# A change to a kernel

A Trainium2 kernel in Tile. Each change is traced through the code before it is run; then its result is given, and at the end why.

## The inputs

From the reference program:

~~~python
D_MODEL = 2048
BATCH = 1
SEQ = 256
DEPTH = 2
D_MIX = D_MODEL
HEAD_DIM = 64
ATTN_WIDTH = D_MIX // 2
N_Q_HEADS = ATTN_WIDTH // HEAD_DIM
N_KV_HEADS = max(1, N_Q_HEADS // 8)
KV_WIDTH = N_KV_HEADS * HEAD_DIM
WINDOW = 128
ATTN_BLOCK = 128
SSM_WIDTH = D_MIX // 4
SSM_GROUP = 16
SSM_GROUPS = SSM_WIDTH // SSM_GROUP
SSM_STATE = 64
DT_MIN = 1e-3
DT_MAX = 1e-1
GMLP_WIDTH = D_MIX - ATTN_WIDTH - SSM_WIDTH
GMLP_CHUNK = 128
GMLP_HEAD = 128
GMLP_GROUPS = GMLP_WIDTH // GMLP_HEAD
D_IN_PROJ = ATTN_WIDTH + 2 * KV_WIDTH + SSM_WIDTH + 2 * GMLP_WIDTH
D_FF = -(-8 * D_MODEL // (3 * 256)) * 256
EPS = 1e-5
kernel_name = "hybrid_parallel_heads_s5_gmlp_swa"
_first_inputs = setup_inputs
_narrow_inputs = setup_inputs
~~~

The reference program's inputs, by name, type and shape:

~~~text
x: float32 [1, 256, 2048]
norm_mix: float32 [2, 2048]
w_in: float32 [2, 2048, 2816]
attn_sinks: float32 [2, 16]
ssm_lam_re: float32 [2, 32, 64]
ssm_lam_im: float32 [2, 32, 64]
ssm_log_dt: float32 [2, 32]
ssm_b_re: float32 [2, 32, 64, 16]
ssm_b_im: float32 [2, 32, 64, 16]
ssm_c_re: float32 [2, 32, 16, 64]
ssm_c_im: float32 [2, 32, 16, 64]
ssm_d: float32 [2, 512]
ssm_w_glu: float32 [2, 512, 512]
gmlp_ln_g: float32 [2, 512]
gmlp_ln_b: float32 [2, 512]
gmlp_w_s: float32 [2, 4, 128, 128]
gmlp_b_s: float32 [2, 4, 128]
out_norm_attn: float32 [2, 1024]
out_norm_ssm: float32 [2, 512]
out_norm_gmlp: float32 [2, 512]
w_out: float32 [2, 2048, 2048]
norm_ffn: float32 [2, 2048]
w_gate: float32 [2, 2048, 5632]
w_up: float32 [2, 2048, 5632]
w_down: float32 [2, 5632, 2048]
norm_final: float32 [2048]
~~~

## The kernel

This version passes the check below. Parts that the changes do not touch are left out, as marked.

~~~python
import contextlib
import math
import numpy as np
import concourse.bass as bass
import concourse.tile as tile
from concourse import bacc, mybir
from concourse.bass_utils import run_bass_kernel_spmd
F32 = mybir.dt.float32
F32R = mybir.dt.float32r
AF = mybir.ActivationFunctionType
ALU = mybir.AluOpType
L = 2
D = 2048
KD = D // 128
DFF = 5632
NFF = DFF // 512
NIN = 2816
EPS = 1e-5
NEG = -3.0e38
MAGIC = 12582912.0
TWO_PI = 2.0 * math.pi
C1 = 6.28125
C2 = float((np.array([TWO_PI - C1], np.float32).view(np.uint32) & np.uint32(0xFFFFF000)).view(np.float32)[0])
C3 = float(np.float32(TWO_PI - C1 - C2))
SIN_SCALE = TWO_PI * (1.0 - 4e-7)
PERM = np.array([4 * (p % 32) + p // 32 for p in range(128)])
FF_SETS = [[0, 1, 2, 3], [4, 5, 6, 7], [8, 9, 10]]
C_K, C_V, C_U, C_ZU, C_ZV = 1024, 1152, 1280, 1792, 2304
def out_tiles():
    order = [(0, 0), (0, 1), (1, 0), (1, 1), None, (0, 3), (1, 3), (0, 2), (1, 2)]
    order += [(2, k) for k in (0, 1, 3, 2)] + [(3, k) for k in (0, 1, 3, 2)]
    return order
def down_parts(s):
    n = len(s)
    if n > 3:
        return [(c, range(n)) for c in range(4)]
    return [(0, range(n - 1)), (1, range(n - 1)), (0, [n - 1]), (1, [n - 1]), (2, range(n)), (3, range(n))]
def stream_plan():
    plan = []
    for l in range(L):
        for c in (0, C_K, 512, C_U, C_ZV, C_ZU):
            w = 256 if c == C_K else 512
            plan += [("w_in", l, k, c, w) for k in range(w // 128)]
        for t in out_tiles():
            plan += [("ssm_w_glu", l, 0, 0, 512)] if t is None else [("w_out", l, t[1], 512 * t[0], 512)]
        for s in FF_SETS:
            for c in s:
                plan += [("w_gate", l, k, 512 * c, 512) for k in range(4)]
                plan += [("w_up", l, k, 512 * c, 512) for k in range(4)]
            for n, part in down_parts(s):
                plan += [("w_down", l, s[i], 512 * n, 512) for i in part]
    return plan
def pack_weights(arrs):
    plan = stream_plan()
    out = np.empty((len(plan), 2, 128, 1024), np.float32)
    for i, (name, l, k, c, w) in enumerate(plan):
        kt = 2048 // w
        blk = arrs[name][l][k * kt * 128:(k + 1) * kt * 128, c:c + w]
        out[i] = blk.reshape(2, kt // 2, 128, w).transpose(0, 2, 1, 3).reshape(2, 128, 1024)
    return out.reshape(-1, 128, 1024)
def cols(a):
    return np.ascontiguousarray(a.reshape(a.shape[0], -1, 128).transpose(2, 0, 1))
def layout(arrs):
    f = np.float32
# ... lines 65 to 88 left out
    def state(a):
        return a.reshape(L, 16, 2, 64).transpose(2, 3, 0, 1).reshape(128, L * 16)
    ldt = np.broadcast_to(arrs["ssm_log_dt"][:, :, None], (L, 32, 64))
    m["prm"] = np.ascontiguousarray(
        np.stack([state(arrs["ssm_lam_re"]), state(arrs["ssm_lam_im"]), state(ldt)], 1))
    def pairs(a):
        return a.reshape(L, 16, 2, 64, 16).transpose(2, 3, 0, 1, 4).reshape(128, L, 4, 4, 16)
    bc = [pairs(arrs["ssm_b_re"]), pairs(arrs["ssm_b_im"]),
          pairs(arrs["ssm_c_re"].swapaxes(2, 3)), pairs(arrs["ssm_c_im"].swapaxes(2, 3))]
    m["bc"] = np.ascontiguousarray(
        np.stack(bc, 0).transpose(2, 3, 1, 0, 4, 5).reshape(L, 4, 128, 256))
    return m
class Split:
    def __init__(self, parts):
        self.parts = parts
    def _at(self, i, k0, k1):
        hi, lo, base = self.parts[k0 // 8 if len(self.parts) > 1 else 0]
        return (hi, lo)[i][:, k0 - base:k1 - base]
    def hi(self, k0, k1):
        return self._at(0, k0, k1)
    def lo(self, k0, k1):
        return self._at(1, k0, k1)
class Homes:
    TAGS = (
        (),
        ('whi', 'wlo'),
        ('xh', 'xl', 'ya', 'yb'),
        ('stash', 'S', 'U4', 'st', 'wst', 'v', 'bb'),
    )
    def __init__(self, pools):
        self.home = {t: p for ts, p in zip(self.TAGS, pools) for t in ts}
        self.rest = pools[0]
    def tile(self, shape, dtype, tag, name, bufs=1):
        return self.home.get(tag, self.rest).tile(shape, dtype, tag=tag, name=name, bufs=bufs)
class Builder:
    def __init__(self, nc, tc, pools, dr):
        self.nc, self.tc, self.dr = nc, tc, dr
        self.const, self.work, self.ps, self.dram = pools
        self.tasks = []
        self.prep_busy = False
        self.used = {}
        self.plan = stream_plan()
    NRAW, NH = 5, 4
    FINE = 3
    LEAD_HI, LEAD_LO = 3, 2
    def stream_init(self):
        self.raw, self.hi, self.lo = {}, {}, {}
        self.n_dma = self.n_hi = self.n_lo = self.cur = 0
        self.total = 2 * len(self.plan)
    def pump(self, most=99):
        nc = self.nc
        while most > 0 and self.n_dma < self.total and self.n_dma < self.n_lo + self.NRAW:
            most -= 1
            j = self.n_dma
            t = self.work.tile([128, 1024], F32, tag="raw", name="raw", bufs=self.NRAW)
            nc.sync.dma_start(out=t, in_=self.dr["wts"][j])
            self.raw[j] = t
            self.n_dma += 1
    def split_hi(self):
        j = self.n_hi
        h = self.work.tile([128, 1024], F32R, tag="whi", name="whi", bufs=self.NH)
        w = 512 if j < self.FINE else 1024
        for o in range(0, 1024, w):
            self.nc.scalar.activation(out=h[:, o:o + w], in_=self.raw[j][:, o:o + w], func=AF.Copy)
        self.hi[j] = h
        self.n_hi += 1
    def split_lo(self):
        j = self.n_lo
        o = self.work.tile([128, 1024], F32R, tag="wlo", name="wlo", bufs=self.NH)
        r = self.raw.pop(j)
        w = 512 if j < self.FINE else 1024
        for i in range(0, 1024, w):
            self.nc.vector.tensor_tensor(out=o[:, i:i + w], in0=r[:, i:i + w], in1=self.hi[j][:, i:i + w], op=ALU.subtract)
        self.lo[j] = o
        self.n_lo += 1
        self.pump()
    def take_half(self):
# ... lines 166 to 168 left out
        self.pump()
        while True:
            a = self.n_hi < self.total and self.n_hi <= i + min(self.LEAD_HI, 1 + i // 2) and self.n_hi < self.n_dma
            if a:
                self.split_hi()
            b = self.n_lo < self.n_hi and self.n_lo <= i + min(self.LEAD_LO, i // 2)
            if b:
                self.split_lo()
            if not (a or b):
                break
        self.cur += 1
        return self.hi[i], self.lo[i]
    def spawn(self, gen, delay=0):
        t = {"g": gen, "w": delay, "done": False}
        self.tasks.append(t)
        return t
    def _step(self, t):
        try:
            w = next(t["g"])
            t["w"] = w if w else 0
        except StopIteration:
            t["done"] = True
            self.tasks.remove(t)
    def tick(self, cap=6):
        n = 0
        for t in list(self.tasks):
            if t["done"]:
                continue
            if t["w"] > 0:
                t["w"] -= 1
            elif n < cap:
                self._step(t)
                n += 1
    def need(self, *ts):
        for t in ts:
            while not t["done"]:
                self.stalls = getattr(self, "stalls", 0) + 1
                self.tick()
    def acc(self):
        return [self.ps.tile([128, 512], F32, tag="acc", name="acc", bufs=4) for _ in range(2)]
    LIMITS = {"side": 4, "sc": 2, "pT": 2, "t4": 4}
    def grab(self, tag):
        while self.used.get(tag, 0) >= self.LIMITS[tag]:
            yield 0
        self.used[tag] = self.used.get(tag, 0) + 1
        if tag == "side":
            return self.ps.tile([128, 512], F32, tag="side", name="side", bufs=4)
        w = {"t4": 1024, "sc": 516}.get(tag, 512)
        return self.work.tile([128, w], F32, tag=tag, name=tag, bufs=self.LIMITS[tag])
    def take(self, tag, n):
        while self.used.get(tag, 0) >= n:
            yield 0
        self.used[tag] = self.used.get(tag, 0) + 1
    def drop(self, tag):
        self.used[tag] -= 1
    def unit(self, acc, xs, k, wh, wl, n, first, last, ms=(0, 1)):
        nc = self.nc
        xh, xl = xs.hi(k, k + 1), xs.lo(k, k + 1)
        for m in ms:
            o = acc[m][:, 0:n]
            a, b = xh[:, 0, 128 * m:128 * m + 128], xl[:, 0, 128 * m:128 * m + 128]
            nc.tensor.matmul(out=o, lhsT=a, rhs=wh, start=first, stop=False)
            nc.tensor.matmul(out=o, lhsT=a, rhs=wl, start=False, stop=False)
            nc.tensor.matmul(out=o, lhsT=b, rhs=wh, start=False, stop=last)
    def dense(self, acc, xs, ks, n=512, first=True, last=True, ready=None):
        per = 1024 // n
        wh = wl = None
        for i, k in enumerate(ks):
            if ready is not None:
                self.need(ready[k])
            if i % per == 0:
                wh, wl = self.take_half()
            o = n * (i % per)
            self.unit(acc, xs, k, wh[:, o:o + n], wl[:, o:o + n], n,
                      first and i == 0, last and i == len(ks) - 1)
            if n == 512 or i % 2:
                self.tick()
    def dense_tail(self, acc, xs, ks):
        ks = list(ks)
        self.dense(acc, xs, ks[:-8], last=False)
        halves = [self.take_half() for _ in range(4)]
        for m in range(2):
            for i, k in enumerate(ks[-8:]):
                wh, wl = halves[i // 2]
                o = 512 * (i % 2)
                self.unit(acc, xs, k, wh[:, o:o + 512], wl[:, o:o + 512], 512, False, i == 7, ms=(m,))
    @staticmethod
    def events():
        return [{"done": False} for _ in range(8)]
    def rstd_from(self, out, ss, scale):
        nc = self.nc
        w = out.shape[-1]
        t = self.work.tile([128, 2], F32, tag="ms", name="ms", bufs=4)[:, 0:w]
        nc.vector.tensor_scalar(out=t, in0=ss, scalar1=scale, scalar2=EPS, op0=ALU.mult, op1=ALU.add)
        nc.gpsimd.tensor_tensor(out=out, in0=t, in1=self.nh[:, 0:w], op=ALU.pow)
    def new_x_norm(self):
        ss = self.work.tile([128, 2, 4], F32, tag="ss", name="ss", bufs=2)
        rs = self.work.tile([128, 2], F32, tag="rs", name="rs", bufs=2)
        return {"ss": ss, "rs": rs, "n": 0, "tasks": {}}
    def x_stats(self, nrm, n):
        nc = self.nc
        junk = yield from self.grab("t4")
        for m in range(2):
            nc.scalar.activation(out=junk[:, 512 * m:512 * m + 512], in_=self.x[:, m, 512 * n:512 * n + 512], func=AF.Square,
                                 accum_out=nrm["ss"][:, m, n:n + 1])
        self.drop("t4")
        nrm["n"] += 1
        if nrm["n"] == 4:
            t = self.work.tile([128, 2], F32, tag="ms", name="ms", bufs=4)
            nc.vector.tensor_reduce(out=t, in_=nrm["ss"], op=ALU.add, axis=mybir.AxisListType.X)
            self.rstd_from(nrm["rs"], t, 1.0 / D)
# ... lines 280 to 294 left out
    def turn_T(self, src, dst, ev, k0, gain):
        nc = self.nc
        yield from self.take("st", 2)
        t = self.work.tile([128, 1024], F32, tag="st", name="turn", bufs=2)
# ... lines 299 to 302 left out
        d = self.dram.tile([4, 32, 4, 256], F32, tag="turned", name="turned", bufs=4)
# ... lines 304 to 310 left out
        q = self.work.tile([128, 1024], F32, tag="qT", name="quad", bufs=2)
# ... lines 312 to 315 left out
        for c in range(0, 8, step):
# ... lines 317 to 319 left out
            if gain is None:
                nc.scalar.activation(out=h, in_=qv[:, c:c + step], func=AF.Copy)
                nc.vector.tensor_tensor(out=o, in0=qv[:, c:c + step], in1=h.bitcast(F32), op=ALU.subtract)
            else:
                g = gain[:, k:k + 1]
                nc.scalar.activation(out=h, in_=qv[:, c:c + step], func=AF.Copy, scale=g)
# ... lines 326 to 328 left out
            if c % 4 == 4 - step:
                ev[(k0 + c // 2) // 2]["done"] = True
        self.drop("qT")
    def x_chunk_turned(self, nrm, ev, n, gofs, l, pre):
        pre()
        yield 0
        yield from self.turn_T(lambda m: self.x[:, m, 512 * n:512 * n + 512], self.X, ev, 4 * n,
                               self.gains[:, l, gofs:gofs + 16])
        yield from self.x_stats(nrm, n)
    def x_chunk(self, nrm, ev, n, gofs, l, pre=None):
        if pre is not None:
            pre()
            yield 8
        yield from self.to_T(lambda k, m: self.x[:, m, 512 * n + 128 * k:512 * n + 128 * k + 128],
                             self.X, ev, 4 * n, 2, self.gains[:, l, gofs:gofs + 16])
        if l == 0 and gofs == 0:
            yield 5 - n
        yield from self.x_stats(nrm, n)
    def evac_T(self, ps, dst, k0, gain):
        nc = self.nc
        if gain is None:
            o = dst.hi(k0, k0 + 2).rearrange("p a b -> p (a b)")
            q = dst.lo(k0, k0 + 2).rearrange("p a b -> p (a b)")
            nc.scalar.activation(out=o, in_=ps, func=AF.Copy)
            nc.vector.tensor_tensor(out=q, in0=ps, in1=o, op=ALU.subtract)
            return
        for i in range(2):
            for kk in range(2):
# ... lines 357 to 359 left out
                if i == 0:
                    nc.scalar.activation(out=h, in_=src, func=AF.Copy, scale=gain[:, k:k + 1])
                else:
                    nc.vector.scalar_tensor_tensor(out=o, in0=src, scalar=gain[:, k:k + 1],
                                                   in1=h.bitcast(F32), op0=ALU.mult, op1=ALU.subtract)
    def small(self, name):
        return self.const.tile([128, 32], F32, name=name, tag=name)
    def reduce_turns(self, dst, src, tmp, mul):
        nc = self.nc
        nc.vector.tensor_scalar(out=tmp, in0=src, scalar1=mul, scalar2=MAGIC, op0=ALU.mult, op1=ALU.add)
        nc.vector.tensor_scalar(out=tmp, in0=tmp, scalar1=MAGIC, scalar2=None, op0=ALU.subtract)
        nc.vector.scalar_tensor_tensor(out=dst, in0=src, scalar=mul, in1=tmp, op0=ALU.mult, op1=ALU.subtract)
    def ssm_small(self):
# ... lines 373 to 378 left out
        TT = lambda o, a, b, op: v.tensor_tensor(out=o, in0=a, in1=b, op=op)
# ... lines 380 to 399 left out
        P = [128, 32, 5]
        self.pfr, self.pfi, self.pfn = [self.const.tile(P, F32, name=n, tag=n) for n in ("pfr", "pfi", "pfn")]
        self.per, self.pei = [self.const.tile([128, 32, 4], F32, name=n, tag=n) for n in ("per", "pei")]
        self.cre, self.cim, self.rho4, self.phh, self.phl = [self.small(n) for n in ("cre", "cim", "rho4", "phh", "phl")]
        A = [(self.pfr[:, :, d], self.pfi[:, :, d]) for d in range(5)]
# ... lines 405 to 444 left out
        hr = self.work.tile([128, 32], F32R, tag="smh", name="smh", bufs=1)
# ... lines 446 to 449 left out
        yield 0
    def ssm_store(self, ct):
        if ct in (0, 3):
            t = self.work.tile([128, 3584], F32, tag="stash", name="stash", bufs=1)
            S = self.work.tile([128, 512], F32, tag="S", name="S", bufs=1)
        else:
            t = self.work.tile([128, 4096], F32, tag=("ya", "yb")[ct - 1], name="stashb", bufs=1)
            S = t[:, 3584:4096]
        st = {"all": t[:, 0:3584], "cs": t[:, 2816:3328], "S": S.rearrange("p (o a b) -> p o a b", o=2, b=64)}
        o = 0
        for nm, w in (("wr", 512), ("wi", 512), ("m", 512), ("gr", 640), ("gn", 640), ("cos", 256), ("sin", 256), ("d0", 256)):
            st[nm] = t[:, o:o + w]
            o += w
        return st
    def ssm_load(self, l, ct):
        st = self.stash[(l, ct)] = self.ssm_store(ct)
        save, turns = self.saved[l][ct]
        for o in range(2):
            self.nc.sync.dma_start(out=st["all"][:, 512 * o:512 * o + 512],
                                   in_=turns[o].rearrange("c (q g) s -> q c (g s)", q=4))
        self.nc.sync.dma_start(out=st["all"][:, 1024:3584], in_=save)
        yield 2
    def load_bc(self):
        if not self.bc_order:
            return
        self.bc = self.work.tile([128, 4, 4, 16], F32, tag="bc", name="bc", bufs=1)
        self.nc.sync.dma_start(out=self.bc.rearrange("p a b c -> p (a b c)"), in_=self.dr["bc"][self.bc_order.pop(0)])
    def ssm_prep(self, l, ct, save=None):
        nc = self.nc
        v, pool = nc.vector, nc.gpsimd
        s0 = 16 * l + 4 * ct
        while self.prep_busy or not self.small_done:
            yield 0
        self.prep_busy = True
        st = self.stash[(l, ct)] = self.ssm_store(ct if save is None else 0 if l else 2)
        bc = self.bc
        slow = 12 if l else 0
        geng = pool if l else v
        c3 = lambda t, n: t[:, s0:s0 + 4].unsqueeze(2).to_broadcast([128, 4, n])
        v3 = lambda t: t.rearrange("p (a b) -> p a b", b=64)
        it = self.iota.unsqueeze(1).to_broadcast([128, 4, 64])
        cs = st["cs"]
        def cmul(eng, out, t, ar, pr, ai, pi, op, nq):
            sh = [128, 4, nq, 16]
            t, o = [z[:, 0:64 * nq].rearrange("p (a q b) -> p a q b", q=nq, b=16) for z in (t, out)]
            e = lambda a: a.unsqueeze(2).to_broadcast(sh)
            f = lambda p: p[:, s0:s0 + 4].unsqueeze(3).to_broadcast(sh)
            eng.tensor_tensor(out=t, in0=e(ai), in1=f(pi), op=ALU.mult)
            eng.tensor_tensor(out=o, in0=e(ar), in1=f(pr), op=ALU.mult)
            eng.tensor_tensor(out=o, in0=o, in1=t, op=op)
        def spread(out, src, n):
            o = out.rearrange("p (a b) -> p a b", b=32)
            i = src[:, 0:16 * n].rearrange("p (a b) -> p a b", b=16)
            for h in range(2):
                nc.scalar.activation(out=o[:, :, 16 * h:16 * h + 16], in_=i, func=AF.Copy, scale=self.half[:, h:h + 1])
        def turn(et):
            if save is not None:
                return None
            ps = yield from self.grab("side")
            for g in range(4):
                nc.tensor.transpose(ps[:, 128 * g:128 * g + 128], et[:, 128 * g:128 * g + 128], self.ident)
            return ps
        def turned(nm, ps, et):
            if save is None:
                nc.scalar.activation(out=st[nm], in_=ps, func=AF.Copy)
                self.drop("side")
                return
            v.transpose(out=st[nm].rearrange("p (q g j) -> p g q j", q=4, g=4),
                        in_=et.rearrange("p (g q j) -> p g q j", g=4, q=4))
        bb = self.work.tile([128, 2, 4, 16], F32, tag="bb", name="bb", bufs=1)
        t4 = st["gn"][:, 320:384].rearrange("p (a b) -> p a b", b=16)
        for o, p, q, op in ((0, 0, 1, ALU.subtract), (1, 1, 0, ALU.add)):
            pool.tensor_tensor(out=bb[:, o], in0=bc[:, p], in1=c3(self.cre, 16), op=ALU.mult)
            pool.tensor_tensor(out=t4, in0=bc[:, q], in1=c3(self.cim, 16), op=ALU.mult)
            pool.tensor_tensor(out=bb[:, o], in0=bb[:, o], in1=t4, op=op)
        cmul(pool, st["d0"], st["wi"][:, 256:512], bb[:, 0], self.per, bb[:, 1], self.pei, ALU.subtract, 4)
        yield 0
        cmul(geng, st["m"], cs, bc[:, 2], self.pfr, bc[:, 3], self.pfi, ALU.subtract, 5)
        cmul(pool, st["wr"], st["gn"], bc[:, 2], self.pfn, bc[:, 3], self.pfr, ALU.subtract, 5)
        cmul(pool, st["wi"][:, 0:256], st["wi"][:, 256:512], bb[:, 1], self.per, bb[:, 0], self.pei, ALU.add, 4)
        yield 1 + slow
        spread(st["gr"], st["m"], 20)
        yield 0
        et = self.work.tile([128, 512], F32, tag="et", name="et", bufs=1)
        spread(et, st["d0"], 16)
        f, g, h = cs[:, 256:512], cs[:, 0:256], st["m"][:, 0:256]
        v.tensor_tensor(out=v3(f), in0=c3(self.phh, 64), in1=it, op=ALU.mult)
        v.tensor_tensor(out=v3(g), in0=c3(self.phl, 64), in1=it, op=ALU.mult)
        yield 0
        ps = yield from turn(et)
        v.tensor_tensor(out=h, in0=f, in1=g, op=ALU.add)
        v.tensor_scalar(out=h, in0=h, scalar1=MAGIC, scalar2=MAGIC, op0=ALU.add, op1=ALU.subtract)
# ... lines 542 to 547 left out
        yield 0
        turned("wr", ps, et)
        et = self.work.tile([128, 512], F32, tag="pt", name="et", bufs=1)
        spread(et, st["wi"], 16)
        yield 0
        nc.scalar.activation(out=st["sin"], in_=f, func=AF.Sin, scale=SIN_SCALE)
        nc.scalar.activation(out=st["cos"], in_=g, func=AF.Sin, scale=-SIN_SCALE, bias=self.hpi)
        yield slow
        ps = yield from turn(et)
        brep = self.work.tile([128, 2, 4, 32], F32, tag="et", name="brep", bufs=1)
        spread(brep.rearrange("p o a b -> p (o a b)"), bb.rearrange("p o a b -> p (o a b)"), 8)
        pool.memset(st["m"][:, 0:96], 0.0)
        pool.tensor_copy(out=v3(st["d0"]), in_=c3(self.rho4, 64))
        pool.memset(v3(st["d0"])[:, :, 0:1], 0.0)
        yield 0
        turned("wi", ps, et)
        yield slow
        ps = yield from self.grab("side")
        for o, nm in ((0, "gr"), (1, "gn")):
            for g in range(4):
                nc.tensor.matmul(out=ps[32 * g:32 * g + 32, 0:128], lhsT=brep[:, o, g],
                                 rhs=st[nm][:, 160 * g:160 * g + 128], start=(o == 0), stop=(o == 1))
        yield 0
        nc.scalar.activation(out=st["m"][:, 96:224], in_=ps[:, 0:128], func=AF.Copy)
        self.drop("side")
        yield 1
        if save is None:
            rows = self.dram.tile([128, 512], F32, tag="rows", name="rows", bufs=2)
        else:
            save, turns = save
            rows = save[:, 0:512]
        for q in range(4):
            nc.sync.dma_start(out=rows[32 * q:32 * q + 32].rearrange("c (g t) -> g c t", g=4),
                              in_=st["m"][:, 96 - 32 * q:224 - 32 * q])
        if save is None:
            yield 2
            nc.sync.dma_start(out=st["m"], in_=rows)
        else:
            for o in (0, 512):
                for a in range(4):
                    nc.sync.dma_start(out=turns[o // 512][:, :, 32 * a:32 * a + 32],
                                      in_=st["all"][32 * a:32 * a + 32, o:o + 512].rearrange("c (r j) -> c r j", j=32))
                    yield 1
            nc.sync.dma_start(out=save[:, 512:2560], in_=st["all"][:, 1536:3584])
        self.prep_busy = False
        yield 1
    def ssm_u(self, acc, rs):
        nc = self.nc
        u = yield from self.grab("t4")
        for m in range(2):
            nc.scalar.activation(out=u[:, 512 * m:512 * m + 512], in_=acc[m], func=AF.Copy, scale=rs[:, m:m + 1])
        yield 0
        U4 = self.work.tile([128, 16, 64], F32, tag="U4", name="U4", bufs=1)
        for m in range(2):
            nc.vector.transpose(out=U4[:, :, 32 * m:32 * m + 32],
                                in_=u[:, 512 * m:512 * m + 512].rearrange("p (a b) -> p a b", b=32))
        self.drop("t4")
        self.yssm = yield from self.grab("t4")
        self.U4 = U4
        yield 1
    def ssm_main(self, l, ct):
        nc = self.nc
        v = nc.vector
        st = self.stash[(l, ct)]
        U4 = self.U4
        ps = yield from self.grab("side")
        for g in range(4):
            for o, nm in ((0, "wr"), (1, "wi")):
                nc.tensor.matmul(out=ps[:, 256 * o + 64 * g:256 * o + 64 * g + 64],
                                 lhsT=st[nm][:, 128 * g:128 * g + 128], rhs=U4[:, 4 * ct + g, :])
        yield 4
        yield from self.take("st", 2)
        stt = self.work.tile([128, 4, 256], F32, tag="st", name="st", bufs=2)
# ... lines 621 to 623 left out
        TT = lambda o, x, y, op: v.tensor_tensor(out=o, in0=x, in1=y, op=op)
# ... lines 625 to 630 left out
        TT(a, a, b, ALU.add)
        TT(c, c, d, ALU.subtract)
        v.tensor_tensor_scan(out=b, data0=st["d0"], data1=a, initial=0.0, op0=ALU.mult, op1=ALU.add)
        v.tensor_tensor_scan(out=d, data0=st["d0"], data1=c, initial=0.0, op0=ALU.mult, op1=ALU.add)
        yield 0
        v3 = lambda t: t.rearrange("p (a b) -> p a b", b=64)
        S = st["S"]
        TT(a, b, cos, ALU.mult)
        TT(c, d, sin, ALU.mult)
        TT(S[:, 0], v3(a), v3(c), ALU.subtract)
        yield 0
        TT(a, d, cos, ALU.mult)
        TT(c, b, sin, ALU.mult)
        TT(S[:, 1], v3(a), v3(c), ALU.add)
        yield 2
        ps = yield from self.grab("side")
        for g in range(4):
            o = ps[:, 64 * g:64 * g + 64]
            nc.tensor.matmul(out=o, lhsT=st["m"][:, 128 * g:128 * g + 128], rhs=U4[:, 4 * ct + g, :],
                             start=True, stop=False)
            o = o[:, 1:64]
            nc.tensor.matmul(out=o, lhsT=st["gr"][:, 160 * g + 32:160 * g + 160], rhs=S[:, 0, g, 0:63],
                             start=False, stop=False)
            nc.tensor.matmul(out=o, lhsT=st["gn"][:, 160 * g + 32:160 * g + 160], rhs=S[:, 1, g, 0:63],
                             start=False, stop=True)
            if g == 1:
                yield 0
        yield 1
        for g in range(4):
            k = 4 * ct + g
            v.scalar_tensor_tensor(out=a[:, 64 * g:64 * g + 64], in0=U4[:, k, :],
# ... lines 662 to 672 left out
    def glu_T(self):
        nc = self.nc
        yb = self.work.tile([128, 2, 8, 256], F32R, tag="yb", name="yb", bufs=1)
        self.Y.parts[1] = (yb[:, 0], yb[:, 1], 8)
        self.y_ready = True
        yield from self.to_T(lambda k, m: self.yssm[:, 512 * m + 128 * k:512 * m + 128 * k + 128],
                             self.Y, self.events(), 8, 2, None)
    def ssm_out(self, l, acc):
        nc = self.nc
        g = yield from self.grab("t4")
        ss = self.work.tile([128, 2], F32, tag="ss2", name="ss2", bufs=4)
        rs = self.work.tile([128, 2], F32, tag="rs2", name="rs2", bufs=4)
# ... lines 685 to 704 left out
    def branch_T(self, l, y, w, rs, k0):
        nc = self.nc
        for m in range(2):
            sl = y[:, w * m:w * m + w]
            nc.scalar.activation(out=sl, in_=sl, func=AF.Copy, scale=rs[:, m:m + 1])
        yield 0
        yield from self.to_T(lambda k, m: y[:, w * m + 128 * k:w * m + 128 * k + 128],
                             self.Y, self.yev, k0, w // 256, self.gains[:, l, 32:48])
    def kv(self, acc, rs):
        nc = self.nc
        yield from self.take("t4", self.LIMITS["t4"])
        k2 = self.work.tile([128, 2, 2, 2, 2, 64], F32R, tag="t4", name="k2", bufs=self.LIMITS["t4"])
        self.v = self.work.tile([128, 2, 128], F32, tag="v", name="v", bufs=1)
# ... lines 718 to 726 left out
        kT = self.work.tile([128, 2, 2, 256], F32R, tag="kT", name="kT", bufs=1)
# ... lines 728 to 739 left out
    def attn(self, l, cq, acc, rs):
        nc = self.nc
        v = nc.vector
        if self.yattn is None:
            self.yattn = self.work.tile([128, 2048], F32, tag="yattn", name="yattn", bufs=1)
        qs = []
        for m in range(2):
            yield from self.take("t4", self.LIMITS["t4"])
            q = self.work.tile([128, 8, 2, 64], F32R, tag="t4", name="q", bufs=self.LIMITS["t4"])
            src = acc[m].rearrange("p (a b) -> p a b", b=64)
            nc.scalar.activation(out=q[:, :, 0], in_=src, func=AF.Copy, scale=rs[:, m:m + 1])
            v.scalar_tensor_tensor(out=q[:, :, 1], in0=src, scalar=rs[:, m:m + 1],
                                   in1=q[:, :, 0].bitcast(F32), op0=ALU.mult, op1=ALU.subtract)
            qs.append(q)
        yield 2
        for m in range(2):
            yield from self.take("qT", 2)
            qT = self.work.tile([128, 8, 128], F32R, tag="qT", name="qT", bufs=2)
# ... lines 758 to 766 left out
            yield 0
            while self.kT is None:
                yield 0
            left = [2 if m == 0 else 4]
            for h0, nh in ([(0, 4), (4, 4)] if m == 0 else [(h, 2) for h in (0, 2, 4, 6)]):
                self.spawn(self.attn_item(l, cq, qT, m, h0, nh, left))
        self.attn_q += 1
        if self.attn_q == 2:
            while self.attn_done < 12:
                yield 0
            ss = self.work.tile([128, 2], F32, tag="ss2", name="ss2", bufs=4)
            rs2 = self.work.tile([128, 2], F32, tag="rs2", name="rs2", bufs=4)
# ... lines 779 to 785 left out
            yield 3
            while not self.main_done[1]:
                yield 0
            ya = self.work.tile([128, 2, 8, 256], F32R, tag="ya", name="ya", bufs=1)
            self.Y.parts[0] = (ya[:, 0], ya[:, 1], 0)
            yield from self.branch_T(l, self.yattn, 1024, rs2, 0)
    def attn_item(self, l, cq, qT, m, h0, nh, left):
# ... lines 793 to 808 left out
        sm = self.work.tile([128, 8, 4], F32, tag="asm", name="asm", bufs=3)
        mx, nm, den = [sm[:, i, 0:nh] for i in range(3)]
# ... lines 811 to 845 left out
    def gmlp_v(self, l, acc, rs):
        nc = self.nc
        v = nc.vector
        wst = self.work.tile([128, 4, 128], F32, tag="wst", name="wst", bufs=1)
        nc.sync.dma_start(out=wst.rearrange("p a b -> p (a b)"), in_=self.dr["wst"][l])
        lngb = yield from self.grab("t4")
        nc.sync.dma_start(out=lngb,
                          in_=self.dr["lngb"][l:l + 1, :].to_broadcast([128, 1024]))
        g = yield from self.grab("t4")
# ... lines 855 to 858 left out
        bst = self.work.tile([128, 2, 6], F32, tag="bst", name="bst", bufs=1)
        mv = self.work.tile([128, 2, 2], F32, tag="mv", name="mv", bufs=1)
        rv = self.work.tile([128, 2], F32, tag="rv", name="rv", bufs=1)
# ... lines 862 to 891 left out
    def gmlp_u(self, l, acc, rs):
# ... lines 893 to 897 left out
        yield 0
        while self.mix is None:
            yield 0
        v.tensor_tensor(out=u, in0=u, in1=self.mix, op=ALU.mult)
        ss = self.work.tile([128, 2], F32, tag="ss2", name="ss2", bufs=4)
        rs2 = self.work.tile([128, 2], F32, tag="rs2", name="rs2", bufs=4)
# ... lines 904 to 909 left out
        yield 0
        while not self.y_ready:
            yield 0
        yield from self.branch_T(l, u, 512, rs2, 12)
        self.drop("t4")
    def ffn_h(self, c, i, ag, au, rs):
        nc = self.nc
        v = nc.vector
        g = yield from self.grab("t4")
        for m in range(2):
            nc.scalar.activation(out=g[:, 512 * m:512 * m + 512], in_=ag[m], func=AF.Silu, scale=rs[:, m:m + 1])
        self.gbuf = g
        yield 0
    def ffn_u(self, i, au, rs):
        nc = self.nc
        v = nc.vector
        g = self.gbuf
        for m in range(2):
            sl = slice(512 * m, 512 * m + 512)
            v.scalar_tensor_tensor(out=g[:, sl], in0=au[m], scalar=rs[:, m:m + 1], in1=g[:, sl],
                                   op0=ALU.mult, op1=ALU.mult)
        yield 0
        yield from self.turn_T(lambda m: g[:, 512 * m:512 * m + 512], self.Y, self.hev, 4 * i, None)
        self.drop("t4")
    def add_x(self, acc, n):
        for m in range(2):
            xs = self.x[:, m, 512 * n:512 * n + 512]
            self.nc.vector.tensor_tensor(out=xs, in0=xs, in1=acc[m], op=ALU.add)
    def build(self):
# ... lines 939 to 941 left out
        W = self.work
        self.x = cst.tile([128, 2, 2048], F32, name="x")
        xh = W.tile([128, 16, 256], F32R, tag="xh", name="xh")
        xl = W.tile([128, 16, 256], F32R, tag="xl", name="xl")
        self.X = Split([(xh, xl, 0)])
        self.Y = Split([None, None])
        self.ident = cst.tile([128, 128], F32, name="ident")
        self.identr = cst.tile([128, 128], F32R, name="identr")
        consts = cst.tile([128, 512], F32, name="consts")
        self.mask, self.keep, self.iota = consts[:, 0:256], consts[:, 256:384], consts[:, 384:448]
        self.half = consts[:, 448:450]
        self.gains = cst.tile([128, L, 48], F32, name="gains")
        self.sinks = cst.tile([128, L, 16], F32, name="sinks")
        self.nsinks = cst.tile([128, L, 16], F32, name="nsinks")
        self.sinks8 = cst.tile([128, L, 16], F32, name="sinks8")
        self.bs = cst.tile([128, 16], F32, name="bs")[:, 0:4 * L].rearrange("p (a b) -> p a b", b=4)
        self.dskip = cst.tile([128, L, 16], F32, name="dskip")
        self.prm = cst.tile([128, 3, 32], F32, name="prm")
        self.nh = cst.tile([128, 2], F32, name="nh")
        self.hpi = cst.tile([128, 1], F32, name="hpi")
        self.stash = {}
        self.stream_init()
        nc.vector.memset(self.nh, -0.5)
# ... lines 965 to 967 left out
        for c in range(2):
            nc.sync.dma_start(out=self.x[:, :, 256 * c:256 * c + 256], in_=dr["x"][0, :, :, 256 * c:256 * c + 256])
        for n in range(1, 4):
            self.pump(1)
            nc.sync.dma_start(out=self.x[:, :, 512 * n:512 * n + 512], in_=dr["x"][n])
        nc.sync.dma_start(out=consts, in_=dr["consts"])
        self.bc_order = [(0, ct) for ct in (3, 0, 1, 2)] + [(1, ct) for ct in range(4)]
        self.load_bc()
        for t, nm in ((self.prm, "prm"), (self.sinks, "sinks"), (self.bs, "bs"), (self.dskip, "dskip")):
            nc.sync.dma_start(out=t, in_=dr[nm])
        nc.scalar.activation(out=self.hpi, in_=self.hpi, func=AF.Copy)
        nc.vector.tensor_copy(out=self.identr, in_=self.ident)
        nrm = self.new_x_norm()
        xev = self.events()
        for n in range(4):
            self.spawn(self.x_chunk(nrm, xev, n, 0, 0), delay=(0, 3, 7, 10)[n])
        self.small_done = False
        preps = {}
        def prep0():
            yield 15
            nc.vector.tensor_scalar(out=self.nsinks, in0=self.sinks, scalar1=-1.0, scalar2=None, op0=ALU.mult)
            nc.vector.tensor_scalar(out=self.sinks8, in0=self.sinks, scalar1=8.0, scalar2=None, op0=ALU.mult)
            yield from self.ssm_small()
            self.small_done = True
            yield from self.ssm_prep(0, 3, save=self.saved[0][3])
        def kept(l, ct):
            a = self.dram.tile([128, 2560], F32, name=f"saved{l}{ct}", tag=f"saved{l}{ct}")
            b = self.dram.tile([2, 32, 16, 128], F32, name=f"turns{l}{ct}", tag=f"turns{l}{ct}")
            return a, b
        self.saved = [[kept(l, ct) for ct in range(4)] for l in range(L)]
        self.spawn(prep0())
        for l in range(L):
            rs = nrm["rs"]
            ready = [xev[k // 2] for k in range(16)]
            for ct in range(3):
                if (l, ct) not in preps:
                    preps[(l, ct)] = self.spawn(self.ssm_load(l, ct) if l else self.ssm_prep(l, ct), delay=l * (13 + 13 * ct))
            D16 = range(16)
            self.y_ready = False
            self.yev = self.events()
            self.mix = self.kT = self.U4 = None
            self.attn_done = self.attn_q = 0
            self.yattn = None
            self.main_done = [False] * 4
            def ssm_one(l, ct):
                while self.U4 is None or not preps[(l, ct)]["done"]:
                    yield 0
                yield from self.ssm_main(l, ct)
                self.main_done[ct] = True
                if ct == 0:
                    preps[(l, 3)] = self.spawn(self.ssm_load(l, 3))
            def ssm_chain(l=l):
                ts = [self.spawn(ssm_one(l, ct)) for ct in range(3)]
                while (l, 3) not in preps:
                    yield 0
                yield from ssm_one(l, 3)
                while not all(self.main_done):
                    yield 0
                yield from self.glu_T()
            a = self.acc()
            self.dense(a, self.X, D16, ready=ready)
            self.spawn(self.attn(l, 0, a, rs))
            a = self.acc()
            self.dense(a, self.X, D16, n=256)
            self.spawn(self.kv(a, rs))
            a = self.acc()
            self.dense(a, self.X, D16)
            self.spawn(self.attn(l, 1, a, rs))
            a = self.acc()
            self.dense(a, self.X, D16)
            self.spawn(self.ssm_u(a, rs))
            tssm = self.spawn(ssm_chain())
            a = self.acc()
            self.dense(a, self.X, D16)
            self.spawn(self.gmlp_v(l, a, rs))
            a = self.acc()
            self.dense(a, self.X, D16)
            self.spawn(self.gmlp_u(l, a, rs))
            rdy = [self.yev[k // 2] for k in range(16)]
            nrm = self.new_x_norm()
            xev = self.events()
            accs, cnt = {}, {}
            for t in out_tiles():
                if t is None:
                    self.need(tssm)
                    a = []
                    for m in range(2):
                        while self.used.get("side", 0) >= 4:
                            self.tick()
                        self.used["side"] = self.used.get("side", 0) + 1
                        a.append(self.ps.tile([128, 512], F32, tag="side", name="side", bufs=4))
                    self.dense(a, self.Y, range(8, 12))
                    self.spawn(self.ssm_out(l, a))
                    continue
                n, kt = t
                f = n not in accs
                if f:
                    accs[n] = self.acc()
                    cnt[n] = 0
                cnt[n] += 1
                self.dense(accs[n], self.Y, range(4 * kt, 4 * kt + 4), first=f, last=cnt[n] == 4, ready=rdy)
                if cnt[n] == 4:
                    self.spawn(self.x_chunk_turned(nrm, xev, n, 16, l, pre=lambda n=n, ac=accs[n]: self.add_x(ac, n)))
            rs = nrm["rs"]
            ready = [xev[k // 2] for k in range(16)]
            if l + 1 < L:
                for ct in range(4):
                    self.spawn(self.ssm_prep(l + 1, ct, save=self.saved[l + 1][ct]), delay=30)
            for si, s in enumerate(FF_SETS):
                self.hev = self.events()
                for i, c in enumerate(s):
                    a = self.acc()
                    self.dense(a, self.X, D16, ready=ready)
                    tgte = self.spawn(self.ffn_h(c, i, a, None, rs))
                    a = self.acc()
                    self.dense(a, self.X, D16)
                    self.need(tgte)
                    self.spawn(self.ffn_u(i, a, rs))
                ns = 4 * len(s)
                rdy = [self.hev[k // 2] for k in range(ns)]
# ... lines 1088 to 1092 left out
                for n, part in down_parts(s):
                    a = accs[n] if n in accs else self.acc()
                    fresh = n not in accs
                    accs[n] = a
                    if last and l + 1 == L and n == 3:
                        self.dense_tail(a, self.Y, range(ns))
                    else:
                        ks = [4 * i + j for i in part for j in range(4)]
                        self.dense(a, self.Y, ks, ready=rdy, first=fresh, last=ks[-1] == ns - 1)
                    if part[-1] != len(s) - 1:
                        continue
                    if not last:
                        def add(n=n, a=a):
                            yield 0
                            self.add_x(a, n)
                        self.spawn(add())
                    elif l + 1 < L:
                        self.spawn(self.x_chunk_turned(nrm, xev, n, 0, l + 1, pre=lambda n=n, a=a: self.add_x(a, n)))
                    else:
                        if n == 0:
                            nf = []
                            for i in range(2):
                                while self.used.get("t4", 0) >= 4:
                                    self.tick()
                                self.used["t4"] += 1
                                nf.append(self.work.tile([128, 1024], F32, tag="t4", name="nf", bufs=4))
                                nc.sync.dma_start(out=nf[i], in_=dr["nfin"][0:1, 1024 * i:1024 * i + 1024].to_broadcast([128, 1024]))
                            sqs = []
                            while self.used.get("t4", 0) >= 4:
                                self.tick()
                            self.used["t4"] += 1
                            junk = self.work.tile([128, 1024], F32, tag="t4", name="junk", bufs=4)
                        def fin(m, n=n, a=a):
                            xs = self.x[:, m, 512 * n:512 * n + 512]
                            nc.vector.tensor_tensor(out=xs, in0=xs, in1=a[m], op=ALU.add)
                            nc.scalar.activation(out=junk[:, 512 * m:512 * m + 512], in_=xs, func=AF.Square,
                                                 accum_out=nrm["ss"][:, m, n:n + 1])
                        def times_nf(m, n=n):
                            xs = self.x[:, m, 512 * n:512 * n + 512]
                            nc.vector.tensor_tensor(out=xs, in0=xs, in1=nf[n // 2][:, 512 * (n % 2):512 * (n % 2) + 512],
                                                    op=ALU.mult)
                        def fin2(fin=fin, times_nf=times_nf):
                            for m in range(2):
                                fin(m)
                                times_nf(m)
                                yield 0
# ... lines 1139 to 1142 left out
        base = self.work.tile([128, 2], F32, tag="ms", name="ms", bufs=4)
# ... lines 1144 to 1146 left out
        for m in range(2):
            r = nrm["rs"][:, m:m + 1]
            t = self.work.tile([128, 2], F32, tag="ms", name="ms", bufs=4)
# ... lines 1150 to 1162 left out
def build_program(shapes):
    nc = bacc.Bacc("TRN2", target_bir_lowering=False, num_devices=1, dynamic_dma_scratch_size=1024)
    dr = {n: nc.dram_tensor(n, s, F32, kind="ExternalInput").ap() for n, s in shapes.items()}
    dr["out"] = nc.dram_tensor("out", (2, 128, D), F32, kind="ExternalOutput").ap()
    with tile.TileContext(nc) as tc:
        with contextlib.ExitStack() as st:
            pool = lambda name, **kw: st.enter_context(tc.tile_pool(name=name, bufs=1, **kw))
            cst = pool("const")
            homes = Homes([pool(f"work{i}") for i in range(len(Homes.TAGS))])
            ps = pool("ps", space=bass.MemoryType.PSUM)
            dram = pool("dram", space=bass.MemoryType.DRAM)
            with tc.manual_schedule():
                b = Builder(nc, tc, (cst, homes, ps, dram), dr)
                b.build()
    return nc, b
def kernel(**inputs):
    arrs = {k: np.asarray(v) for k, v in inputs.items()}
    m = layout(arrs)
    nc, _ = build_program({k: v.shape for k, v in m.items()})
    nc.finalize()
    r = run_bass_kernel_spmd(nc, [m], core_ids=[0])
    o = np.asarray(r.results[0]["out"])
    res = np.empty((2, 128, D), np.float32)
    res[:, PERM] = o
    return res.reshape(1, 256, D)
~~~

## The check

Each version is built for the chip and then run in the instruction-level simulator with its race detector on. The run must end, and the outputs must be finite and agree with the reference within bounds. A version can fail by a data race, a semaphore race, a deadlock, NaN or inf, wrong values, a read of memory that it has not written, or a refusal by the build. The simulator fills memory that was never written with NaN and refuses most reads of bytes that still belong to an earlier tile. Tile gives a tile its slot at its first write; tiles of one tag take their slots in the order in which the code first writes them, while other ready work may be reordered; a deadlock over slots is found when the kernel is built.

## Change 1, to the kernel above

~~~diff
--- before.py
+++ after.py
@@ -126,6 +126,7 @@
         self.const, self.work, self.ps, self.dram = pools
         self.tasks = []
         self.prep_busy = False
+        self.leaving = set()
         self.used = {}
         self.plan = stream_plan()
     NRAW, NH = 5, 4
@@ -462,12 +463,18 @@
             o += w
         return st
     def ssm_load(self, l, ct):
+        rest, turns, flag = self.saved[l][ct]
+        while not flag:
+            yield 0
         st = self.stash[(l, ct)] = self.ssm_store(ct)
-        save, turns = self.saved[l][ct]
-        for o in range(2):
-            self.nc.sync.dma_start(out=st["all"][:, 512 * o:512 * o + 512],
-                                   in_=turns[o].rearrange("c (q g) s -> q c (g s)", q=4))
-        self.nc.sync.dma_start(out=st["all"][:, 1024:3584], in_=save)
+        st["ready"] = True
+        if l:
+            for o in range(2):
+                self.nc.sync.dma_start(out=st["all"][:, 512 * o:512 * o + 512],
+                                       in_=turns[o].rearrange("c (q g) s -> q c (g s)", q=4))
+        else:
+            self.nc.sync.dma_start(out=st["all"][:, 0:1024], in_=turns)
+        self.nc.sync.dma_start(out=st["all"][:, 1024:3584], in_=rest)
         yield 2
     def load_bc(self):
         if not self.bc_order:
@@ -478,10 +485,11 @@
         nc = self.nc
         v, pool = nc.vector, nc.gpsimd
         s0 = 16 * l + 4 * ct
-        while self.prep_busy or not self.small_done:
+        home = ct if save is None else 0 if l else 2
+        while self.prep_busy or not self.small_done or home in self.leaving:
             yield 0
         self.prep_busy = True
-        st = self.stash[(l, ct)] = self.ssm_store(ct if save is None else 0 if l else 2)
+        st = self.stash[(l, ct)] = self.ssm_store(home)
         bc = self.bc
         slow = 12 if l else 0
         geng = pool if l else v
@@ -503,19 +511,19 @@
             for h in range(2):
                 nc.scalar.activation(out=o[:, :, 16 * h:16 * h + 16], in_=i, func=AF.Copy, scale=self.half[:, h:h + 1])
         def turn(et):
-            if save is not None:
+            if l:
                 return None
             ps = yield from self.grab("side")
             for g in range(4):
                 nc.tensor.transpose(ps[:, 128 * g:128 * g + 128], et[:, 128 * g:128 * g + 128], self.ident)
             return ps
         def turned(nm, ps, et):
-            if save is None:
+            if l:
+                v.transpose(out=st[nm].rearrange("p (q g j) -> p g q j", q=4, g=4),
+                            in_=et.rearrange("p (g q j) -> p g q j", g=4, q=4))
+            else:
                 nc.scalar.activation(out=st[nm], in_=ps, func=AF.Copy)
                 self.drop("side")
-                return
-            v.transpose(out=st[nm].rearrange("p (q g j) -> p g q j", q=4, g=4),
-                        in_=et.rearrange("p (g q j) -> p g q j", g=4, q=4))
         bb = self.work.tile([128, 2, 4, 16], F32, tag="bb", name="bb", bufs=1)
         t4 = st["gn"][:, 320:384].rearrange("p (a b) -> p a b", b=16)
         for o, p, q, op in ((0, 0, 1, ALU.subtract), (1, 1, 0, ALU.add)):
@@ -570,27 +578,34 @@
         yield 0
         nc.scalar.activation(out=st["m"][:, 96:224], in_=ps[:, 0:128], func=AF.Copy)
         self.drop("side")
+        self.prep_busy = False
+        if save is not None:
+            self.leaving.add(home)
+        self.spawn(self.place(st, save, l, home))
+    def place(self, st, save, l, home):
+        queue = self.nc.sync
         yield 1
+        rows = save[0][:, 0:512] if save else self.dram.tile([128, 512], F32, tag="rows", name="rows", bufs=2)
+        for q in range(4):
+            queue.dma_start(out=rows[32 * q:32 * q + 32].rearrange("c (g t) -> g c t", g=4),
+                            in_=st["m"][:, 96 - 32 * q:224 - 32 * q])
+        yield 1 if save else 2
         if save is None:
-            rows = self.dram.tile([128, 512], F32, tag="rows", name="rows", bufs=2)
+            queue.dma_start(out=st["m"], in_=rows)
+            st["ready"] = True
+            return
+        rest, turns, flag = save
+        queue.dma_start(out=rest[:, 512:2560], in_=st["all"][:, 1536:3584])
+        if l:
+            for o in range(2):
+                for a in range(4):
+                    yield 1
+                    queue.dma_start(out=turns[o][:, :, 32 * a:32 * a + 32],
+                                    in_=st["all"][32 * a:32 * a + 32, 512 * o:512 * o + 512].rearrange("c (r j) -> c r j", j=32))
         else:
-            save, turns = save
-            rows = save[:, 0:512]
-        for q in range(4):
-            nc.sync.dma_start(out=rows[32 * q:32 * q + 32].rearrange("c (g t) -> g c t", g=4),
-                              in_=st["m"][:, 96 - 32 * q:224 - 32 * q])
-        if save is None:
-            yield 2
-            nc.sync.dma_start(out=st["m"], in_=rows)
-        else:
-            for o in (0, 512):
-                for a in range(4):
-                    nc.sync.dma_start(out=turns[o // 512][:, :, 32 * a:32 * a + 32],
-                                      in_=st["all"][32 * a:32 * a + 32, o:o + 512].rearrange("c (r j) -> c r j", j=32))
-                    yield 1
-            nc.sync.dma_start(out=save[:, 512:2560], in_=st["all"][:, 1536:3584])
-        self.prep_busy = False
-        yield 1
+            queue.dma_start(out=turns, in_=st["all"][:, 0:1024])
+        flag.append(True)
+        self.leaving.discard(home)
     def ssm_u(self, acc, rs):
         nc = self.nc
         u = yield from self.grab("t4")
@@ -643,6 +658,8 @@
         TT(c, b, sin, ALU.mult)
         TT(S[:, 1], v3(a), v3(c), ALU.add)
         yield 2
+        while "ready" not in st:
+            yield 0
         ps = yield from self.grab("side")
         for g in range(4):
             o = ps[:, 64 * g:64 * g + 64]
@@ -992,8 +1009,8 @@
             yield from self.ssm_prep(0, 3, save=self.saved[0][3])
         def kept(l, ct):
             a = self.dram.tile([128, 2560], F32, name=f"saved{l}{ct}", tag=f"saved{l}{ct}")
-            b = self.dram.tile([2, 32, 16, 128], F32, name=f"turns{l}{ct}", tag=f"turns{l}{ct}")
-            return a, b
+            b = self.dram.tile([2, 32, 16, 128] if l else [128, 1024], F32, name=f"turns{l}{ct}", tag=f"turns{l}{ct}")
+            return a, b, []
         self.saved = [[kept(l, ct) for ct in range(4)] for l in range(L)]
         self.spawn(prep0())
         for l in range(L):
~~~

### Trace

1. The diff, hunk by hunk.
   - `__init__`: new `self.leaving = set()`.
   - `ssm_load`: polls `flag`, sets `st["ready"]`, and for layer 0 loads `all[:, 0:1024]` straight from `turns`.
   - `ssm_prep` head: `home` is computed first and the wait gains `home in self.leaving`. Tags touched: `stash`, `ya`, `yb`, `S`.
   - `turn`/`turned`: the choice is now by `l`, so (0,3) takes the PE transpose through a `side` PSUM tile.
   - `ssm_prep` tail: `prep_busy` is cleared early, `home` may enter `leaving`, and the placing DMAs move to a spawned task, `place`.
   - `ssm_main`: polls `"ready" in st` before the second `side` grab.
   - `kept`: layer 0 `turns` becomes `[128, 1024]`, and the tuple gains a list.

2. Names and shapes. `rest, turns, flag = self.saved[l][ct]` matches `return a, b, []`. In `place`, `save` is that tuple, so `save[0][:, 0:512]` is `rest`. `ssm_prep` no longer unpacks `save`. `place` uses `self.nc`, `self.dram` and its arguments only. `ssm_prep`, `turn` and `ssm_load` remain generators. The only caller that unpacks the tuple is `ssm_load`.

3. Bytes of saved (0,3). `ssm_store` lays out wr 0:512, wi 512:1024, m 1024:1536, gr 1536:2176, gn 2176:2816, cos 2816:3072, sin 3072:3328, d0 3328:3584. `place` writes `rest[:, 0:512]` from the four `m` bands, `rest[:, 512:2560]` from `all[:, 1536:3584]`, and `turns` from `all[:, 0:1024]`. The load puts `turns` in 0:1024 and `rest` in 1024:3584. That is 1024 + 2560 = 3584 columns, each written before it is read.

4. Do wr and wi hold the turned form when saved for layer 0? With `l == 0`, `turned` copies the PSUM transpose into `st[nm]`, all 512 columns, as ct 0 to 2 already need it for `ssm_main`. The load is then a plain copy. For layer 1 the DVE 32×32 block transpose remains, and the scatter into `turns[o]` with the rearranged load completes it: the same slices, with `512 * o` in place of `o` and `o // 512`. The Trainium skill's VectorE page states that the DVE transpose makes only 32×32 blocks, which is why the two forms need different stores; `if l` selects consistently in `turn`, `turned`, `place`, `ssm_load` and `kept`.

5. PSUM for the new transposes. `et` has all 512 columns written by `spread(..., 16)`, both halves. `turn` grabs one `side`; `turned` drops it before the next `turn`, and the brep matmul grabs its own only after the second drop. At most one is held by a prep, so no hold-and-wait on `side` arises. `self.ident` is already used by the same path for ct 0 to 2; the line that fills it is left out.

6. First trip of slots in layer 0. `prep0` runs (0,3) with home 2, tag `yb`. At its end `prep_busy=False` and `leaving={2}`, and `place(0,3)` is spawned. Task (0,0) starts in `stash`, then (0,1) in `ya`. Could (0,2) take `yb` while `place(0,3)` still has reads of the old tile to emit? Its loop tests `home in self.leaving`, discarded only after the last `queue.dma_start(out=turns, ...)`. The old tile's accesses are all in the code before the new tile is written.

7. For ct 0 to 2, `save is None`, so nothing enters `leaving`. Can the slot be re-used before `place` ends? `stash` is next taken by `ssm_load(0, 3)`, spawned after `ssm_main(0,0)`, which passed `"ready"`. `ya` in `attn` waits for `main_done[1]`. `yb` in `glu_T` waits for all four. Each of those follows the `m` load in code order.

8. The read of `m` in `ssm_main`. Task `done` now precedes the DMA `out=st["m"], in_=rows`. The first matmuls read wr and wi, and the scans read d0; all are finished by `ssm_prep`. `m`, gr and gn come after `while "ready" not in st`, and `place` sets `ready` after issuing the load, so the write precedes the read in the code and Tile adds the wait. For loaded stores `ready` is set a few lines before the DMAs, but no yield lies between, so no other task sees the gap.

9. Scratch shared between a prep and the preceding `place`. `bb`, `et`, `pt` and `bc` are not touched by `place`. It reads `st["m"][:, 0:224]` and `st["all"]`, which belong to its own tile. When `save` is None, each `place` writes its own DRAM `rows` tile and reads it back itself. `place` tasks are stepped in list order, and (0,0) was spawned a whole prep, over ten ticks, before (0,1), so (0,0)'s read is emitted well before (0,2)'s write.

10. Layer 1. All four preps use home 0, `stash`. After (1,0) ends, (1,1), (1,2) and (1,3) poll until `leaving.discard(0)`; list order then picks (1,1), keeping `bc_order` 0, 1, 2, 3. The last trip (1,3) ends the same way. `ssm_load(1, 0)` could contest `stash` only if (1,3) were still running. A prep takes roughly 65 ticks and a `place` about 20, so four take about 340 plus the delay of 30. The FFN offers 11·32 = 352 ticks in gate and up and 176 in down, plus the load's delay of 13. The sequence was about as long before, since the eight scatters also yielded inside `ssm_prep`.

11. Starvation. `tick` steps at most 6 tasks in list order, and a poller that yields 0 uses a step. `place` is appended at the end. Can six permanent pollers sit ahead of it? For `place(0,1)` the tasks that cannot proceed without it, or without a later `place`, are the second `attn` (on `main_done[1]`), the chain, `ssm_one` 1 and 2, and possibly `gmlp_u` (on `y_ready`): five. The running prep (0,2) finishes by itself. One step remains for `place`.

12. For `place(0,0)` the set would add `ssm_one` 0, giving six if it were spawned after `gmlp_u`. `gmlp_u` is spawned after 16+8+16+16+16+16 = 88 ticks plus stalls. `prep0` starts near tick 16; after `ssm_small` (partly left out), two preps of about 15 ticks bring `place(0,0)` to about tick 50 to 60. It then stands ahead of the `ssm_one` tasks or close to them, with at most five ahead. `place(0,2)` has fewer, since `main_done[1]` can then be set. In layer 1's preparation only three preps poll; the FFN tasks advance by themselves.

13. Tokens held while polling `ready`. `ssm_main` holds one of two `st` tokens and no `side`. `place` takes neither, so the holder's release does not depend on a token it blocks.

14. DMA order. `rest` and `turns` are read by `ssm_load` on the same queue as the writes. The Trainium skill's DMA page says that one queue does not order a read after an earlier DMA's write; the DRAM tiles are Tile tiles, so the completion wait comes from the tracked dependency. `flag` is appended after all writes have been issued, so the load never precedes them in the code.

15. Weighing. No certain fault was found. The residual risk is a build hang through the six-step cap, resting on hidden yields in `ssm_small`. The riskiest new access is the matmul read of `st["m"]` after the prep task is already done; `while "ready" not in st` with `st["ready"] = True` after the load closes it. The forecast is a pass.

Verdict before the run: it passes the check (chance of passing: 80 in 100).

### Result

The version passed the check.

## Why change 1 passed

A near version deadlocked:

~~~text
DeadlockException: Deadlock detected!
Tile stash_3919 (needed by I-3923, InstTensorTensor from kernel.py::529) is waiting for a slot of tag 'stash' (without tag= or offset=, a tile's tag is its name) of pool 'work3' (bufs=1); all of that tag's slots are held by stash_3273.
Tile raw_4119 (needed by I-4120, InstDMACopy from kernel.py::144) is waiting for a slot of tag 'raw' (without tag= or offset=, a tile's tag is its name) of pool 'work0' (bufs=5); all of that tag's slots are held by raw_4005, raw_4029, raw_4053, raw_4072, raw_4093.
If the tiles on a line above must be live at the same time, raise bufs= for their tag or give some of them another tag.
[cut]
~~~

From that version to this one:

~~~diff
--- before.py
+++ after.py
@@ -127,4 +127,5 @@
         self.tasks = []
         self.prep_busy = False
+        self.leaving = set()
         self.used = {}
         self.plan = stream_plan()
@@ -485,8 +486,9 @@
         v, pool = nc.vector, nc.gpsimd
         s0 = 16 * l + 4 * ct
-        while self.prep_busy or not self.small_done:
+        home = ct if save is None else 0 if l else 2
+        while self.prep_busy or not self.small_done or home in self.leaving:
             yield 0
         self.prep_busy = True
-        st = self.stash[(l, ct)] = self.ssm_store(ct if save is None else 0 if l else 2)
+        st = self.stash[(l, ct)] = self.ssm_store(home)
         bc = self.bc
         slow = 12 if l else 0
@@ -578,6 +580,8 @@
         self.drop("side")
         self.prep_busy = False
-        self.spawn(self.place(st, save, l))
-    def place(self, st, save, l):
+        if save is not None:
+            self.leaving.add(home)
+        self.spawn(self.place(st, save, l, home))
+    def place(self, st, save, l, home):
         queue = self.nc.sync
         yield 1
@@ -602,4 +606,5 @@
             queue.dma_start(out=turns, in_=st["all"][:, 0:1024])
         flag.append(True)
+        self.leaving.discard(home)
     def ssm_u(self, acc, rs):
         nc = self.nc
~~~

The easiest break is layer 1. Its four preps all use home 0, so each takes the single slot of `stash`. `self.prep_busy = False` now comes before `place` has emitted its reads of `st["all"]`, among them eight scatters with a `yield 1` before each.

In the near version the next prep could write its new tile in code ahead of those reads. The message fits this: `stash_3919`, needed by an InstTensorTensor, waits for a slot held by `stash_3273`. The instruction is likely a Pool op, the one with `out=t4`, since `t4` lies in `st["gn"]`. The old tile likely waits for scatters that stand later on the sync queue, behind the `raw_4119` load. That load waits for one of the five `raw` slots, whose splits likely stand behind the new prep's own work. The message does not print the whole cycle.

This version adds `self.leaving.add(home)`, and the next prep polls `home in self.leaving` until `self.leaving.discard(home)` after the last store. Every access to the old tile then precedes the new tile's first write in the code. In the kernel before the change, `prep_busy` stayed set until all stores were issued. That a slot frees only after all its tile's accesses is how Tile releases a tile; the message shows only that the slot is still held.

On a chip. No chip run of this version is shown, and a pass in the simulator leaves that open.

The trace in hindsight. Step 6 states the deciding order for `yb`, and step 10 carries it to `stash` with `leaving.discard(0)`. Step 15 names the `m` read as riskiest, whereas the near run broke on the slot.

Step 2 is false: "The only caller that unpacks the tuple is `ssm_load`"; `place` also has `rest, turns, flag = save`. So is its claim that `place` uses `self.nc`, `self.dram` and its arguments only: `place` also calls `self.leaving.discard(home)`.

Step 10's "roughly 65 ticks" is a guess: the printed yields of a layer 1 prep give 47, and six left-out lines plus waiting may add more. Its 20 for `place`, 352 and 176 recount correctly. Steps 11 and 12 estimate which tasks poll, and step 12 leans on the partly left-out `ssm_small`. The pass settles the doubts about starvation and, from step 10, about `ssm_load(1, 0)` for this build.

To carry over. When a busy flag is released before a spawned task has emitted its last reads of a single-slot tile, check that something still keeps the next writer of that tag later in the code.
